# A change to a kernel

A Trainium2 kernel in raw Bass. Each change is traced through the code before it is run; then its result is given, and at the end why.

## The inputs

From the reference program:

~~~python
D_MODEL = 1024
BATCH = 1
SEQ = 1024
DEPTH = 2
N_EVEN = (DEPTH + 1) // 2
N_ODD = DEPTH // 2
HEAD_DIM = 64
EPS = 1e-6
A_WIDTH = D_MODEL // 2
A_EXPAND = 128
A_HEADS = A_WIDTH // A_EXPAND
A_HEAD_V = A_WIDTH // A_HEADS
A_CHUNK = 32
B_WIDTH = D_MODEL - A_WIDTH
B_HEADS = B_WIDTH // HEAD_DIM
DILATED_PATTERNS = ((128, 1), (512, 4), (2048, 16))
B_QBLOCK = 128
EVEN_IN = 4 * A_WIDTH + 3 * B_WIDTH
C_HEADS = D_MODEL // HEAD_DIM
C_KV_HEADS = 4
C_GROUP = C_HEADS // C_KV_HEADS
C_KV_WIDTH = C_KV_HEADS * HEAD_DIM
CMP_LEN = 32
CMP_STRIDE = 16
CMP_HIDDEN = 2 * HEAD_DIM
SLC_BLOCK = 64
SLC_TOPN = 8
SLC_QBLOCK = 32
WIN = 512
WIN_QBLOCK = 128
ODD_IN = D_MODEL + 6 * C_KV_WIDTH + 3 * C_HEADS
D_FF = -(-8 * D_MODEL // (3 * 256)) * 256
kernel_name = 'hybrid_hgrn2_dilated_nsa_trunk'
_drawn_inputs = setup_inputs
def setup_inputs(seed: int = 0) -> dict:
    key = jax.random.key(seed)
    ks = jax.random.split(key, 20)
    def nrm(k, shape, scale):
        return jax.random.normal(k, shape, jnp.float32) * scale
    def gain(k, shape):
        return 1.0 + 0.02 * jax.random.normal(k, shape, jnp.float32)
    return {
        'x': nrm(ks[0], (BATCH, SEQ, D_MODEL), 1.0),
        'attn_norm': gain(ks[1], (DEPTH, D_MODEL)),
        'ffn_norm': gain(ks[2], (DEPTH, D_MODEL)),
        'hy_w_in': nrm(ks[3], (N_EVEN, D_MODEL, EVEN_IN), D_MODEL ** -0.5),
        'hy_lb_logits': nrm(ks[4], (N_EVEN, A_WIDTH), 0.1),
        'hy_o_gain': gain(ks[5], (N_EVEN, A_WIDTH)),
        'hy_q_gain': gain(ks[6], (N_EVEN, HEAD_DIM)),
        'hy_k_gain': gain(ks[7], (N_EVEN, HEAD_DIM)),
        'hy_w_out': nrm(ks[8], (N_EVEN, D_MODEL, D_MODEL), D_MODEL ** -0.5),
        'nsa_w_in': nrm(ks[9], (N_ODD, D_MODEL, ODD_IN), D_MODEL ** -0.5),
        'nsa_q_gain': gain(ks[10], (N_ODD, HEAD_DIM)),
        'nsa_k_gain': gain(ks[11], (N_ODD, 3, HEAD_DIM)),
        'nsa_cmp_pe': nrm(ks[12], (N_ODD, 2, CMP_LEN, HEAD_DIM), 0.1),
        'nsa_cmp_w1': nrm(ks[13], (N_ODD, 2, CMP_LEN * HEAD_DIM, CMP_HIDDEN), (CMP_LEN * HEAD_DIM) ** -0.5),
        'nsa_cmp_w2': nrm(ks[14], (N_ODD, 2, CMP_HIDDEN, HEAD_DIM), CMP_HIDDEN ** -0.5),
        'nsa_w_out': nrm(ks[15], (N_ODD, D_MODEL, D_MODEL), D_MODEL ** -0.5),
        'ffn_w_gate': nrm(ks[16], (DEPTH, D_MODEL, D_FF), D_MODEL ** -0.5),
        'ffn_w_up': nrm(ks[17], (DEPTH, D_MODEL, D_FF), D_MODEL ** -0.5),
        'ffn_w_down': nrm(ks[18], (DEPTH, D_FF, D_MODEL), D_FF ** -0.5),
    }
def setup_inputs(seed=0):
    import zlib
    import numpy as np
    out = dict(_drawn_inputs(seed))
    spreads = {}
    factors = {'attn_norm': 3.107,
     'ffn_norm': 2.864,
     'hy_o_gain': 5.926,
     'hy_q_gain': 8.0,
     'hy_k_gain': 8.0,
     'nsa_q_gain': 8.0,
     'nsa_k_gain': 8.0}
    for name, (base, spread) in spreads.items():
        noise = np.random.default_rng([zlib.crc32(name.encode()), seed]).standard_normal(out[name].shape)
        drawn = base * np.exp(spread * noise) if base else spread * noise
        out[name] = __import__('jax').numpy.asarray(drawn.astype(out[name].dtype))
    for name, factor in factors.items():
        out[name] = (out[name] * factor).astype(out[name].dtype)
    return out
~~~

## The kernel

This version passes the check below. Parts that the changes do not touch are left out, as marked.

~~~python
import math
from contextlib import ExitStack
import concourse.bass as bass
import numpy as np
from concourse import mybir
F32 = mybir.dt.float32
F32R = mybir.dt.float32r
I32 = mybir.dt.int32
ALU = mybir.AluOpType
ACT = mybir.ActivationFunctionType
AX = mybir.AxisListType
P = 128
SEQ = 1024
DM = 1024
TT = SEQ // P
KD = DM // P
HD = 64
HA = HD + 2
EPS = 1e-6
NEG = -1e30
BANK = 512
A_WIDTH = DM // 2
A_HEADS = 4
B_HEADS = 8
EVEN_IN = 4 * A_WIDTH + 3 * (DM - A_WIDTH)
C_HEADS = 16
KV_HEADS = 4
GROUP = C_HEADS // KV_HEADS
KV_W = KV_HEADS * HD
ODD_IN = DM + 6 * KV_W + 3 * C_HEADS
CMP_LEN, CMP_STRIDE, CMP_HIDDEN = 32, 16, 2 * HD
N_CMP = (SEQ - CMP_LEN) // CMP_STRIDE + 1
CMP_PAD = 64
SLC = 64
N_SLC = SEQ // SLC
# ... lines 36 to 38 left out
class Stage:
# ... lines 40 to 50 left out
    def sb(self, name, shape, dt=F32):
        return self.ctx.enter_context(self.nc.sbuf_tensor(f"{self.name}_{name}", shape, dt))
    def ps(self, name, shape, dt=F32):
        return self.ctx.enter_context(self.nc.psum_tensor(f"{self.name}_{name}", shape, dt))
    def sem(self, name):
        self.sems.append(self.nc.alloc_semaphore(f"{self.name}_{name}"))
        return self.sems[-1]
# ... lines 58 to 61 left out
def mix_out_stage(nc, name, mixed, hT, w, x_sb, gain, ident, o_gain=None, o_gate=None, o_ss=None):
    a_hi, a_lo = hT
    M, H = "mixed", "next"
# ... lines 65 to 69 left out
    RW = 4
    with Stage(nc, name) as st:
        raw = st.sb("raw", [P, RW, BANK])
# ... lines 73 to 289 left out
def ffn_stage(nc, name, hT, w_gate, w_up, w_down, x_sb, out=None):
# ... lines 291 to 295 left out
    S = TT // 2
# ... lines 297 to 302 left out
    with Stage(nc, name) as st:
        raw = st.sb("raw", [P, 2, KD, P])
# ... lines 305 to 366 left out
        def _(pe):
# ... lines 368 to 381 left out
            def down(g):
                G = GROUPS[g]
# ... lines 384 to 448 left out
        def _(dve):
# ... lines 450 to 457 left out
            def add(g, p):
# ... lines 459 to 465 left out
            for f in range(NF):
# ... lines 467 to 478 left out
                for half in range(2):
                    dve.wait_ge(act_hi, f * 2 + half + 1)
                    nc.vector.tensor_tensor(a_lo[:, slot, half * HALF:(half + 1) * HALF], sg[:, half, :],
                                            a_hi[:, slot, half * HALF:(half + 1) * HALF].bitcast(F32),
                                            ALU.subtract).then_inc(act_lo, 1)
                if g is not None:
                    for n in of_group[g][R:]:
                        low_down(n)
                        _, p, k = tiles[n]
# ... lines 488 to 494 stand in the diff
    NB = BANK // P
    BLK = SEQ // D8
    CB = P // D8
    width = [D8 - s for s in range(D8)]
    off = [BLK * sum(width[:s]) for s in range(D8 + 1)]
    TINY = 2.0 ** -64
    with Stage(nc, "hg") as st:
# ... lines 502 to 513 left out
        lev2 = st.sb("lev", [P, 2, NL, SEQ])
# ... lines 515 to 532 left out
        lb_in, lb_exp, lb_step, setup = st.sem("lb_in"), st.sem("lb_exp"), st.sem("lb_step"), st.sem("setup")
# ... lines 534 to 539 left out
        cols = lambda c0: proj[:, c0:c0 + A_WIDTH].rearrange("(t p) (i x v) -> p t i x v", p=P, x=2, v=V)
        q_cols, f_cols, v_cols = cols(0), cols(A_WIDTH), cols(2 * A_WIDTH)
# ... lines 542 to 547 stand in the diff
            return w[:, :, 0, :], w[:, :, 1, :]
        def near_of(ap, s):
# ... lines 550 to 552 left out
        def _(sp):
            with nc.allow_non_contiguous_dma(reason="a bound per partition"):
                sp.dma_start(lb0[:], lb_logits.rearrange("o (h k) -> k (o h)", k=P)).then_inc(lb_in, 16)
# ... lines 556 to 558 left out
            def load_v(it, x):
                sp.dma_start(v[:, x, :, :], v_cols[:, :, bass.ds(it, 1), x, :].rearrange("p t o v -> p t (o v)")).then_inc(v_in[x], 16)
            for x in range(2):
                load_qf(0, x)
                load_v(0, x)
            with sp.Fori(1, HEADS // 2) as it:
                for x in range(2):
                    sp.wait_ge(tr_done, it * 4 + 2 * x - 2)
                    load_qf(it, x)
                    sp.wait_ge(u_done, it * (2 * TT) + (x + 1) * TT - 2 * TT)
# ... lines 569 to 574 stand in the diff
            pool.wait_ge(setup, 3)
            nc.gpsimd.memset(m_near, 1.0).then_inc(setup, 1)
            pool.wait_ge(setup, 4)
# ... lines 578 to 580 left out
            for n, h in enumerate(LEVELS):
                nc.gpsimd.memset(halves(m_lev[n], h)[1], 1.0)
            ins = nc.gpsimd.memset(state[:], 0.0)
            ins.then_inc(setup, 1)
            pool.wait_ge(setup, 5)
            for n, h in enumerate(LEVELS):
                right = halves(m_lev[n], h)[1]
                nc.gpsimd.affine_select(out=right, in_=right, compare_op=ALU.is_ge, fill=0.0, base=0,
                                        pattern=[[-2 * h, P // (2 * h)], [0, h]], channel_multiplier=1).then_inc(setup, 1)
            near_m = m_near.rearrange("p (n c) -> p n c", c=D8)
            nc.gpsimd.affine_select(out=near_m, in_=near_m, compare_op=ALU.is_ge, fill=0.0, base=0,
                                    pattern=[[-D8, CB], [0, D8]], channel_multiplier=1).then_inc(setup, 1)
            pool.wait_ge(setup, 6 + NL)
            for n, h in enumerate(LEVELS):
                right = halves(m_lev[n], h)[1]
                nc.gpsimd.affine_select(out=right, in_=right, compare_op=ALU.is_ge, fill=0.0, base=h - 1,
# ... lines 597 to 602 stand in the diff
            def body(it, last):
                for x in range(2):
# ... lines 605 to 672 left out
        def _(act):
# ... lines 674 to 698 left out
            def take(it, x, c):
# ... lines 700 to 705 left out
                nc.scalar.activation(dst[:, c, bass.ds(it, 1), x, :].rearrange("p o v -> p (o v)"),
                                     ps_o[:, 0, 0:V], ACT.Copy).then_inc(o_taken, 1)
            def chunk(it, x, c):
# ... lines 709 to 712 left out
                nc.scalar.activation(kt[:, c % 2, :], ps_k, ACT.Copy).then_inc(kt_done, 1)
                if c:
                    take(it, x, c - 1)
            heads(act, prepare, chunk, lambda it, x: take(it, x, TT - 1))
        @block.vector
# ... lines 718 to 723 stand in the diff
            nc.vector.tensor_tensor(lbs[:, 3, :], lbs[:, 1, :], lbs[:, 2, :], ALU.mult).then_inc(lb_step, 1)
            dve.wait_ge(lb_step, 3)
            nc.vector.tensor_tensor(lbs[:, 4, :], lbs[:, 3, :], lbs[:, 3, :], ALU.subtract).then_inc(lb_step, 1)
            dve.wait_ge(lb_step, 4)
            nc.vector.tensor_scalar(lbs[:, 5, :], lbs[:, 4, :], -1.0, 1.0, ALU.mult, ALU.add).then_inc(lb_step, 1)
            dve.wait_ge(lb_step, 5)
            dve.wait_ge(setup, 7 + 2 * NL)
            def prepare(it, x, part):
# ... lines 732 to 737 left out
                def level_products(n):
                    h = LEVELS[n]
                    to_left, to_right = halves(lev2[:, x, n, :], h)
                    dve.wait_ge(exp_done, head * EXPS + 3 + n)
# ... lines 742 to 747 stand in the diff
                    nc.vector.tensor_scalar(k[:], f[:], -1.0, 1.0, ALU.mult, ALU.add).then_inc(k_done, 1)
                    dve.wait_ge(k_done, head + 1)
                    nc.vector.tensor_scalar(f[:], f[:], TINY, None, ALU.max).then_inc(f_done, 1)
                elif part == 2:
                    dve.wait_ge(lf_done, head + 1)
                    nc.vector.tensor_tensor_scan(b[:], reset[:], f[:], 0.0, ALU.mult, ALU.add).then_inc(b_done, 1)
                    dve.wait_ge(b_done, head + 1)
                    b3 = b[:].rearrange("p (c t) -> p c t", t=P)
                    nc.vector.tensor_tensor(kl.rearrange("p (c t) -> p c t", t=P), b3[:, :, P - 1:P].to_broadcast([P, TT, P]), b3,
                                            ALU.subtract).then_inc(diff_done, 1)
                    for n, h in enumerate(LEVELS):
# ... lines 759 to 762 left out
                        nc.vector.tensor_tensor(to_right, right, middle, ALU.subtract).then_inc(diff_done, 1)
# ... lines 764 to 813 left out
def project_stage(nc, name, x_sb, gain, w, chunks, ident, x=None, rows=None):
    LP, LC = 32, SEQ // 32
# ... lines 816 to 819 left out
    RW, R, RT = 4, 2 * KD, 2
# ... lines 821 to 830 left out
    with Stage(nc, name) as st:
        raw = st.sb("raw", [P, RW, BANK])
# ... lines 833 to 836 left out
        hT = [st.sb(f"hT_{x}", [P, TT, KD, P], F32R) for x in ("hi", "lo")]
# ... lines 838 to 845 left out
        hi, lo = (st.sb(x, [P, RT, BANK], F32R) for x in ("hi", "lo"))
# ... lines 847 to 860 left out
        g_in, ident_set, h_ss_done, h_ms_done, h_root_done, h_rstd_done, h_done, h_tr_done, h_hi_done, h_lo_done = (
            st.sem(n) for n in ("g_in", "ident_set", "h_ss_done", "h_ms_done", "h_root_done", "h_rstd_done", "h_done", "h_tr_done",
                                "h_hi_done", "h_lo_done"))
        pos_done, rows_done, rows_hi, rows_lo, k_done, rows_out = (
# ... lines 865 to 1090 left out
        def _(dve):
            def low(m):
                cols = chunks[m // KD][1]
# ... lines 1094 to 1145 left out
            def make_rows(n):
                slopes = rows[0][n][0]
                of, hi_, lo_ = row_parts(n)
# ... lines 1149 to 1162 left out
            def rows_low(n):
                of, hi_, lo_ = row_parts(n)
# ... lines 1165 to 1175 left out
            for c in range(NC):
                scale = chunks[c][3][3] if c in jobs else 1.0
# ... lines 1178 to 1196 left out
class Branch:
    def __init__(self, kT, v, group, rows, cols, at, span, gate0=0, selected=False):
        self.kT, self.v, self.group, self.rows, self.cols, self.at = kT, v, group, rows, [c for c in cols if c is not None], at
        self.span, self.gate0, self.selected = span, gate0, selected
    def runs(self, dists):
        out = []
        for pos, d in enumerate(dists):
            if d in self.at:
                if out and out[-1][0] + out[-1][1] == pos:
                    out[-1][1] += 1
# ... lines 1207 to 1213 stand in the diff
    V1 = HD + 1
    SEL0 = HA + 2
    TOP = 96
    TC = 32
    SETS = 2
    per_head = branches[0].group == 1
    H = 2 if per_head else GROUP
    ROUNDS = n_heads // H
    units = [(hh if per_head else br, hh, br, strip) for br in range(NB) for hh in range(H) for strip in range(TT // S)]
    U = len(units)
    chunks, of_unit = [], []
    for u, (_, _, br, strip) in enumerate(units):
# ... lines 1226 to 1229 left out
    C = len(chunks)
    pieces, pieces_of = [], []
    for u, (_, _, br, strip) in enumerate(units):
        n0 = len(pieces)
        for x in range(S):
            i = strip * S + x
            k0 = max(0, i + 1 - branches[br].span)
            pieces += [(u, x, j, min(S, i + 1 - j), h) for h, j in enumerate(range(k0, i + 1, S))]
        pieces_of.append(range(n0, len(pieces)))
    M = len(pieces)
    last_of_set = [max(c for c in range(C) if units[chunks[c][0]][0] == s) + 1 for s in range(SETS)]
    last_of_head = [max(c for c in range(C) if units[chunks[c][0]][1] == h) + 1 for h in range(H)]
# ... lines 1242 to 1255 stand in the diff
        pr = st.sb("pr", [P, R, W])
        p_hi, p_lo = (st.sb(n, [P, R, W], F32R) for n in ("p_hi", "p_lo"))
        oT = st.sb("oT", [V1, 2, W])
        spent = st.sb("spent", [P, 2, W])
        rl = st.sb("rl", [P, U, S])
# ... lines 1261 to 1267 stand in the diff
        ps_t = st.ps("ps_t", [P, 1, BANK])
# ... lines 1269 to 1287 stand in the diff
            room = before[:len(before) - len(before) // 4]
            for x, m in enumerate(pieces_of[u]):
                early = room[x * len(room) // len(pieces_of[u])] - AHEAD - EARLY
                if u == 0 or (per_head and units[u][3] == 0):
                    early = of_unit[u][0] - AHEAD - EARLY - S + x * (S - 1) // S
# ... lines 1293 to 1299 left out
        def kv_of(it, s):
            b = branches[0 if per_head else s]
            vv = b.v.rearrange("(t p) (g d) -> p t g d", p=P, d=HD)
            if per_head:
                keys = [part.rearrange("(i s) r t -> i s r t", s=2)[bass.ds(it, 1), s, :, :] for part in b.kT]
                vs = vv.rearrange("p t (i s) d -> p t i s d", s=2)[:, :, bass.ds(it, 1), s, :]
            else:
                g = it
                keys = [part[bass.ds(g, 1), :, :] for part in b.kT]
                vs = vv[:, :, bass.ds(g, 1), :]
            return [x.rearrange("o r t -> (o r) t") for x in keys], vs.rearrange("p t o d -> p t (o d)")
# ... lines 1311 to 1323 left out
        def cold(it, n, depth):
            return isinstance(it, int) and it == 0 and n < depth
        split_events = {c: [s] for c, s in split_at.items()}
        @block.sync
        def _(sp):
            def q_of(it, s):
# ... lines 1330 to 1338 stand in the diff
            def load_qb(it, s):
                qv = q_of(it, s)
# ... lines 1341 to 1367 stand in the diff
                if br:
                    sp.nop(nofuse=True)
                    earlier = units.index((0, hh, 0, strip))
                    sp.wait_ge(s_done, it * C + (of_unit[earlier][-1] + 1 - back * C))
# ... lines 1372 to 1385 stand in the diff
                        load_row(it, 1, u)
                    for u in row_events.get(c - C, []):
                        load_row(it, 0, u)
                    for at, sem, done, load, s in reload:
                        if at == c:
                            sp.wait_ge(sem, it * C + done - C)
                            load(it, s)
            for c in range(C):
                for u in row_events.get(c, []):
# ... lines 1395 to 1415 stand in the diff
                pool.wait_ge(bias_done, 1)
                nc.gpsimd.affine_select(out=temp(1), in_=temp(0), compare_op=ALU.is_ge, fill=NEG, base=WIN - 1 - (SEQ - P),
# ... lines 1418 to 1431 stand in the diff
                i = strip * S + x
                if m == pieces_of[u][0] and strip == 0:
                    pe.wait_ge(qa_in[hh], (it + 1) * (16 * n_qa))
                    pe.wait_ge(ka_in[s], (it + 1) * (16 * n_ka))
                if not cold(it, m, 2):
                    pe.wait_ge(piece_done, it * M + m - 1)
                nc.tensor.matmul(ps_m[:, m % 2, 0:w * P], qa[0:TOP, hh, i * P:(i + 1) * P], ka[0:TOP, s, j * P:(j + w) * P])\
                    .then_inc(m_done, 1)
            def scores(it, c):
                u, j, i0, i1 = chunks[c]
                s, hh, br, strip = units[u]
                w = i1 - i0 + 1
                if c == of_unit[u][0]:
                    pe.wait_ge(row_in[u], (it + 1) * 64)
                    if strip == 0:
                        pe.wait_ge(qb_in[hh], (it + 1) * (16 * n_qb))
                        pe.wait_ge(kb_in[s], (it + 1) * (16 * n_kb))
# ... lines 1449 to 1458 left out
                ins.then_inc(s_done, 1)
            def values(it, c):
                u, j, i0, i1 = chunks[c]
                s, hh, br, strip = units[u]
                w = (i1 - i0 + 1) * P
                t0 = (i0 - strip * S) * P
                if c in first_of_set:
                    pe.wait_ge(v_lo_done, it * SETS + s + 1)
# ... lines 1467 to 1474 left out
            def back(it, u):
                pe.wait_ge(oT_done, it * U + u + 1)
                pe.wait_ge(o_free, it * U + u + 1)
                for n in range(S):
                    ins = nc.tensor.transpose(ps_t[:, 0, n * V1:(n + 1) * V1], oT[:, u % 2, n * P:(n + 1) * P],
                                              ident[0:V1, 0:V1])
                ins.then_inc(t_done, 1)
# ... lines 1482 to 1487 stand in the diff
                for c in range(C):
                    todo = events(maxima_at, it, c, last)
# ... lines 1490 to 1492 left out
                    for i, n in ahead(it, c + AHEAD, last):
# ... lines 1494 to 1501 left out
            rounds(pe, body)
# ... lines 1503 to 1515 stand in the diff
                if not cold(it, c, R):
                    act.wait_ge(lo_done, it * C + c - R + 1)
                nc.scalar.activation(pr[:, c % R, 0:w], ps_s[:, c % RB, 0:w], ACT.Exp).then_inc(p_done, 1)
            def high(it, c):
# ... lines 1520 to 1523 left out
                nc.scalar.activation(p_hi[:, c % R, 0:w], pr[:, c % R, 0:w], ACT.Copy).then_inc(hi_done, 1)
            def evacuate(it, u):
# ... lines 1526 to 1528 left out
                nc.scalar.activation(oT[:, u % 2, :], ps_o[:, u % 2, :], ACT.Copy).then_inc(oT_done, 1)
# ... lines 1530 to 1540 stand in the diff
            high(0, 0)
            def body(it, first, last):
# ... lines 1543 to 1551 left out
                if last:
                    evacuate(it, U - 1)
# ... lines 1554 to 1589 stand in the diff
                at = half * S + x
# ... lines 1591 to 1596 stand in the diff
                if masked:
                    dve.nop(nofuse=True)
                    rows = branches[br].rows[:, SEQ - (far + 1) * P:SEQ - (far + 1 - w) * P]
                    nc.vector.tensor_tensor_reduce(spent[:, m % 2, 0:w * P], ps_m[:, m % 2, 0:w * P], rows.bitcast(F32), 1.0, 2 * NEG,
                                                   ALU.add, ALU.max, top[:, u, at:at + 1]).then_inc(piece_done, 1)
                else:
                    nc.vector.tensor_reduce(top[:, u, at:at + 1], ps_m[:, m % 2, 0:w * P], AX.X, ALU.max).then_inc(piece_done, 1)
# ... lines 1604 to 1611 left out
            def low(it, c):
                w = (chunks[c][3] - chunks[c][2] + 1) * P
                dve.wait_ge(hi_done, it * C + c + 1)
                nc.vector.tensor_tensor(p_lo[:, c % R, 0:w], pr[:, c % R, 0:w], p_hi[:, c % R, 0:w].bitcast(F32),
                                        ALU.subtract).then_inc(lo_done, 1)
            def output(it, u):
                _, hh, br, strip = units[u]
# ... lines 1619 to 1637 left out
                nc.vector.tensor_tensor(dst, o_sb[:], dst, ALU.add)
            def split(it, s):
# ... lines 1640 to 1645 stand in the diff
            split(0, 0)
            low(0, 0)
# ... lines 1648 to 1660 left out
def compress_select_stage(nc, kvT, pe, w1, w2, k_gain, gate_cols, qT, gates, selT, mixed, ident, slopes):
    G, J = KV_HEADS, GROUP
    HALF = CMP_LEN // 2
    COLS = G * SEQ
    NW = G * CMP_PAD
# ... lines 1666 to 1669 left out
    with Stage(nc, "cmpsel") as st:
# ... lines 1671 to 1688 left out
        bias = st.sb("bias", [P, 2, C_HEADS, CMP_PAD])
# ... lines 1690 to 1694 left out
        both = st.sb("both", [P, G, 1 + CMP_PAD])
# ... lines 1696 to 1699 left out
        ps_s = st.ps("ps_s", [P, 2, 2 * BANK])
# ... lines 1701 to 1708 left out
        zeroed, kcp_done, vcp_done, slopes_set, dist_done, bias_step, bias_done, alive_set, force_set, both_set, blocks_set = (
            st.sem(x) for x in ("zeroed", "kcp_done", "vcp_done", "slopes_set", "dist_done", "bias_step", "bias_done",
                                "alive_set", "force_set", "both_set", "blocks_set"))
        s_done, biased, top1_done, e_done, link, pn_done, t_done, pt_done, o_done, o_taken = (
            st.sem(x) for x in ("s_done", "biased", "top1_done", "e_done", "link", "pn_done", "t_done", "pt_done",
                                "o_done", "o_taken"))
# ... lines 1715 to 1717 left out
        def _(sp):
            with nc.allow_non_contiguous_dma(reason="rows of 256 bytes"):
                sp.dma_start(pes[:], pe.rearrange("v (e l) d -> l v e d", e=2)).then_inc(pe_in, 16)
            for v, done in ((0, k_in), (1, v_in)):
                kv = kvT[v * G:(v + 1) * G, 0:HD, :].rearrange("g r t -> r g t")
                to = t_in[:, v, 0:COLS].rearrange("p (g t) -> p g t", g=G)
# ... lines 1724 to 1733 left out
            for n in range(2):
                tok = slice(n * BANK, (n + 1) * BANK)
                for half in range(2):
                    of = qT[:, 0:HD, tok].rearrange("(j e) r t -> e r j t", e=2)[half]
# ... lines 1738 to 1743 left out
        def _(pool):
# ... lines 1745 to 1755 left out
            nc.gpsimd.affine_select(out=alive[:], in_=alive[:], compare_op=ALU.is_ge, fill=0.0, base=-(CMP_LEN - 1),
                                    pattern=[[0, 1]], channel_multiplier=1).then_inc(alive_set, 1)
# ... lines 1758 to 1760 left out
            def make_bias(i):
                if i >= 2:
                    pool.wait_ge(biased, i - 1)
                nc.gpsimd.iota(dist_i[:, i % 2, :], pattern=[[-CMP_STRIDE, CMP_PAD]], base=i * P - (CMP_LEN - 1),
                               channel_multiplier=1).then_inc(dist_done, 1)
# ... lines 1766 to 2002 left out
def trunk(nc, x, attn_norm, ffn_norm, hy_w_in, hy_lb_logits, hy_o_gain, hy_q_gain, hy_k_gain, hy_w_out, nsa_w_in,
# ... lines 2004 to 2010 left out
    def some(parts, first, count=4):
        return [part[first:first + count, :, :] for part in parts]
    proj0 = dram("proj0", (SEQ, EVEN_IN))
    q0T, k0T = dram_parts("q0T", (B_HEADS, HA, SEQ)), dram_parts("k0T", (B_HEADS, HA, SEQ))
# ... lines 2015 to 2019 left out
    selT = dram("selT", (KV_HEADS, N_SLC, SEQ))
    with ExitStack() as whole:
        def sb(ctx, name, shape, dt=F32):
            return ctx.enter_context(nc.sbuf_tensor(name, shape, dt))
        def parts(ctx, name, shape):
            return [ctx.enter_context(nc.sbuf_tensor(f"{name}_{part}", shape, F32R)) for part in ("hi", "lo")]
        x_sb = sb(whole, "x_sb", [P, TT, DM])
        ident = sb(whole, "ident", [P, P])
        def ffn(layer, hT, out=None):
            ffn_stage(nc, f"ffn{layer}", hT, ffn_w_gate[layer, :, :], ffn_w_up[layer, :, :], ffn_w_down[layer, :, :], x_sb, out)
        def mixed_of(ctx, name):
            at = nc.sbuf_base
            mixed = sb(ctx, f"{name}_mixed", [P, TT, DM])
            return mixed, nc.alloc_sbuf_tensor_at(f"{name}_hi", [P, TT, KD, P], F32R, offset=at)
        def natural(col, function=ACT.Copy):
            return (col, BANK, (0, BANK, proj0[:, col:col + BANK], function), None)
        at = 4 * A_WIDTH
        project_stage(nc, "in0", x_sb, attn_norm[0, :], hy_w_in[0, :, :], [
            natural(0, ACT.Silu), natural(3 * BANK, ACT.Silu), natural(BANK, ACT.Sigmoid), natural(2 * BANK),
            (at, BANK, None, (0, B_HEADS, hy_q_gain[0, :], HD ** -0.5, None, q0T)),
            (at + BANK, BANK, None, (0, B_HEADS, hy_k_gain[0, :], 1.0, None, k0T)), natural(at + 2 * BANK)], ident, x,
            ([(slopes(B_HEADS, 0, B_HEADS), q0T), (slopes(C_HEADS, 0, C_HEADS), q1T_parts)], [k0T, k1T]))
# ... lines 2042 to 2053 stand in the diff
            ffn(0, hT)
        def queries(n):
            return (n * BANK, BANK, None, (0, 8, nsa_q_gain[0, :], HD ** -0.5, q1T[8 * n:8 * n + 8, :, :],
                                           some(q1T_parts, 8 * n, 8)))
        def keys_values(n):
            col = DM + 2 * KV_W + n * BANK
            return (col, BANK, (KV_W, KV_W, proj1[:, col + KV_W:col + BANK], ACT.Copy),
# ... lines 2061 to 2065 left out
        with ExitStack() as c:
            mixed, hi = mixed_of(c, "m1")
            with ExitStack() as c2:
                gates = sb(c2, "gates", [P, TT, 3 * C_HEADS])
# ... lines 2070 to 2097 left out
~~~

## The check

Each version is built for the chip and then run in the instruction-level simulator with its race detector on. The run must end, and the outputs must be finite and agree with the reference within bounds. A version can fail by a data race, a semaphore race, a deadlock, NaN or inf, wrong values, a read of memory that it has not written, or a refusal by the build. The simulator fills memory that was never written with NaN and refuses most reads of bytes that still belong to an earlier tile.

## Change 1, to the kernel above

~~~diff
--- before.py
+++ after.py
@@ -488,7 +488,7 @@
                         if p and k == 1:
                             add(g, p - 1)
                     add(g, len(PASSES) - 1)
-def hgrn_stage(nc, proj, lb_logits, mixed, o_ss, ident):
+def hgrn_stage(nc, proj, lb_logits, mixed, o_ss, ident, dilated):
     HEADS, V, D8 = A_HEADS, A_WIDTH // A_HEADS, 4
     LEVELS = (64, 32, 16, 8, 4)
     NL = len(LEVELS)
@@ -542,6 +542,9 @@
         DIFFS = 1 + NL + 1
         EXPS = 1 + DIFFS
         PRODUCTS = 2 + NL + 1
+        iota_done, bias_step, bias_made = (st.sem(n) for n in ("iota_done", "bias_step", "bias_made"))
+        reach = ((128, 1), (512, 4), (2048, 16))
+        d, bias_a = lev2[:, 1, 0, :].bitcast(I32), lev2[:, 1, 1, :]
         block = st.block()
         def halves(ap, h):
             w = ap.rearrange("p (n x h) -> p n x h", x=2, h=h)
@@ -569,6 +572,7 @@
                     load_v(it, x)
         @block.gpsimd
         def _(pool):
+            nc.gpsimd.iota(d, pattern=[[-1, SEQ]], base=SEQ - P, channel_multiplier=1).then_inc(iota_done, 1)
             nc.gpsimd.memset(reset[:], 1.0).then_inc(setup, 1)
             nc.gpsimd.memset(pick[:], 0.0).then_inc(setup, 1)
             nc.gpsimd.memset(m_all[:], 0.0).then_inc(setup, 1)
@@ -597,6 +601,9 @@
                                         pattern=[[2 * h, P // (2 * h)], [0, h]], channel_multiplier=-1).then_inc(setup, 1)
             nc.gpsimd.affine_select(out=near_m, in_=near_m, compare_op=ALU.is_ge, fill=0.0, base=D8 - 1,
                                     pattern=[[D8, CB], [0, D8]], channel_multiplier=-1).then_inc(setup, 1)
+            pool.wait_ge(bias_step, 15)
+            nc.gpsimd.affine_select(out=dilated[:], in_=bias_a, compare_op=ALU.is_ge, fill=NEG, base=SEQ - P,
+                                    pattern=[[-1, SEQ]], channel_multiplier=1).then_inc(bias_made, 1)
         def heads(eng, prepare, chunk, tail):
             for part in range(TT):
                 prepare(0, 0, part)
@@ -718,6 +725,28 @@
         def _(dve):
             dve.wait_ge(lb_in, 16)
             nc.vector.tensor_tensor(lbs[:, 0, :], lb0[:], lb0[:], ALU.subtract).then_inc(lb_step, 1)
+            df, c, r, within = lev2[:, 1, 2, :], lev2[:, 1, 3, :], lev2[:, 1, 4, :].bitcast(I32), lev2[:, 1, 4, :]
+            dve.wait_ge(iota_done, 1)
+            nc.vector.tensor_copy(df, d).then_inc(bias_step, 1)
+            dve.wait_ge(bias_step, 1)
+            nc.vector.tensor_scalar(c, df, float(reach[0][0]), None, ALU.is_le).then_inc(bias_step, 1)
+            for n, (reached, dilation) in enumerate(reach[1:]):
+                at = 2 + 4 * n
+                nc.vector.tensor_scalar(r, d, dilation - 1, None, ALU.bitwise_and).then_inc(bias_step, 1)
+                dve.wait_ge(bias_step, at + 1)
+                nc.vector.tensor_scalar(bias_a, r, 0.0, None, ALU.is_equal).then_inc(bias_step, 1)
+                dve.wait_ge(bias_step, at + 2)
+                nc.vector.scalar_tensor_tensor(within, df, float(reached), bias_a, ALU.is_le, ALU.mult).then_inc(bias_step, 1)
+                dve.wait_ge(bias_step, at + 3)
+                nc.vector.tensor_tensor(c, c, within, ALU.add).then_inc(bias_step, 1)
+                dve.wait_ge(bias_step, at + 4)
+            nc.vector.tensor_scalar(bias_a, c, 0.0, NEG, ALU.is_equal, ALU.mult).then_inc(bias_step, 1)
+            for n, count in enumerate((2, 3)):
+                at = 11 + 2 * n
+                nc.vector.tensor_scalar(within, c, float(count), math.log(count), ALU.is_equal, ALU.mult).then_inc(bias_step, 1)
+                dve.wait_ge(bias_step, at + 1)
+                nc.vector.tensor_tensor(bias_a, bias_a, within, ALU.add).then_inc(bias_step, 1)
+                dve.wait_ge(bias_step, at + 2)
             dve.wait_ge(lb_exp, 1)
             nc.vector.reciprocal(lbs[:, 2, :], lbs[:, 1, :]).then_inc(lb_step, 1)
             dve.wait_ge(lb_step, 2)
@@ -742,6 +771,8 @@
                     nc.vector.tensor_tensor(to_left, to_left, halves(k[:], h)[0], ALU.mult)
                     nc.vector.tensor_tensor(to_right, to_right, halves(q[:], h)[1], ALU.mult).then_inc(g_done, 1)
                 if part == 0:
+                    if x:
+                        dve.wait_ge(bias_made, 1)
                     dve.wait_ge(tr_done, head * 2 + 1)
                     nc.vector.tensor_scalar(f[:], flat, one_lb, lb, ALU.mult, ALU.add).then_inc(f_done, 1)
                     dve.wait_ge(f_done, head * 2 + 1)
@@ -1207,7 +1238,7 @@
                 else:
                     out.append([pos, 1])
         return out
-def attention_stage(nc, name, n_heads, qT, branches, mixed, col0, ident, gates=None, selT=None):
+def attention_stage(nc, name, n_heads, qT, branches, mixed, col0, ident, gates=None, selT=None, raw=None):
     NB = len(branches)
     S = 4
     W = S * P
@@ -1242,14 +1273,14 @@
     AHEAD, EARLY = (4, 2) if per_head else (5, 3)
     R = 6
     RB = 3
-    n_qa, n_qb, n_ka, n_kb = 2 + (selT is not None), 2, 2, 2
+    n_qa, n_qb, n_ka, n_kb = 3 + (selT is not None), 2, 3, 2
     links = 1 if gates is None else 2
     with Stage(nc, name) as st:
         qa, qb = (st.sb(n, [P, H, SEQ], F32R) for n in ("qa", "qb"))
         ka, kb = (st.sb(n, [P, SETS, SEQ], F32R) for n in ("ka", "kb"))
         v_raw = st.sb("v_raw", [P, SETS, TT, HD])
         v_hi, v_lo = (st.sb(n, [P, SETS, TT, V1], F32R) for n in ("v_hi", "v_lo"))
-        base = st.sb("base", [P, SEQ])
+        base = None if raw is not None else st.sb("base", [P, SEQ])
         ident_r = st.sb("ident_r", [P, P], F32R)
         top = st.sb("top", [P, U, TC])
         turned = st.sb("turned", [P, U, TC])
@@ -1261,7 +1292,6 @@
         sc = st.sb("sc", [P, U, S])
         o_sb = st.sb("o", [P, S, HD])
         dilated = gates is None
-        more = st.sb("more", [P, 3, SEQ]) if dilated else None
         ps_m = st.ps("ps_m", [P, 2, BANK])
         ps_s = st.ps("ps_s", [P, RB, BANK])
         ps_o = st.ps("ps_o", [V1, 2, BANK])
@@ -1269,19 +1299,23 @@
         qa_in, qb_in = ([st.sem(f"{x}_in{h}") for h in range(H)] for x in ("qa", "qb"))
         ka_in, kb_in = ([st.sem(f"{x}_in{s}") for s in range(SETS)] for x in ("ka", "kb"))
         v_in = [st.sem(f"v_in{s}") for s in range(SETS)]
-        bias_step, bias_done, bias_tr, cols_hi, cols_done, iota_done = (
-            st.sem(n) for n in ("bias_step", "bias_done", "bias_tr", "cols_hi", "cols_done", "iota_done"))
+        bias_step, bias_done, bias_tr, cols_hi, cols_done = (
+            st.sem(n) for n in ("bias_step", "bias_done", "bias_tr", "cols_hi", "cols_done"))
         row_in = [st.sem(f"row_in{u}") for u in range(U)]
+        rows_done, qa_set, ka_set = (st.sem(n) for n in ("rows_done", "qa_set", "ka_set"))
+        KA_SET = 1 + sum(b.selected for b in branches)
         block_row, setup, m_done, piece_done, top_done, turned_done, s_done, p_done, hi_done, lo_done, pv_done, v_hi_done = (
             st.sem(n) for n in ("block_row", "setup", "m_done", "piece_done", "top_done", "turned_done", "s_done", "p_done", "hi_done",
                                 "lo_done", "pv_done", "v_hi_done"))
         v_lo_done, oT_done, t_done, step, o_free = (st.sem(n) for n in ("v_lo_done", "oT_done", "t_done", "step", "o_free"))
         block = st.block()
         def temp(n):
+            if dilated:
+                return raw[:]
             return pr[:, 2 * n:2 * n + 2, :].rearrange("p a b -> p (a b)")
-        bias_tr_of = [ps_s[:, 0:2, :].rearrange("p a b -> p (a b)"), ps_m[:].rearrange("p a b -> p (a b)")]
+        tr_of = [(n, d) for n, b in enumerate(branches) for d in b.at]
+        tr_flat = ps_s[:, 0:2, :].rearrange("p a b -> p (a b)")
         NBIAS = 1 if dilated else 2
-        reach = ((128, 1), (512, 4), (2048, 16))
         maxima_at = {step: [] for step in range(-C, C)}
         for u in range(U):
             before = of_unit[u - 1]
@@ -1330,9 +1364,12 @@
                 return [part.rearrange("(i s) r t -> i s r t", s=H)[bass.ds(it, 1), s, :, :].rearrange("o r t -> (o r) t")
                         for part in qT]
             def load_qa(it, s):
+                sp.dma_start(qa[0:HD, s, :].bitcast(F32), q_of(it, s)[0][0:HD, :]).then_inc(qa_in[s], 16)
+            def load_q_rows(it, s):
                 qv = q_of(it, s)
-                for to, of in ((qa[0:HA, s, :], qv[0]), (qa[HA:HA + 2, s, :], qv[1][HD:HA, :])):
-                    sp.dma_start(to.bitcast(F32), of).then_inc(qa_in[s], 16)
+                for n in range(2):
+                    at = HD + 2 * n
+                    sp.dma_start(qa[at:at + 2, s, :].bitcast(F32), qv[n][HD:HA, :]).then_inc(qa_in[s], 16)
                 if selT is not None:
                     blocks = selT[bass.ds(it, 1), :, :].rearrange("o r t -> (o r) t")
                     sp.dma_start(qa[SEL0:SEL0 + N_SLC, s, :].bitcast(F32), blocks).then_inc(qa_in[s], 16)
@@ -1341,27 +1378,28 @@
                 for to, of in ((qb[0:HD, s, :], qv[1][0:HD, :]), (qb[HD:P, s, :], qv[0][0:HD, :])):
                     sp.dma_start(to.bitcast(F32), of).then_inc(qb_in[s], 16)
             def load_ka(it, s):
+                sp.dma_start(ka[0:HD, s, :].bitcast(F32), kv_of(it, s)[0][0][0:HD, :]).then_inc(ka_in[s], 16)
+            def load_k_rows(it, s):
                 hi = kv_of(it, s)[0][0]
-                for to, of in ((ka[0:HA, s, :], hi), (ka[HA:HA + 2, s, :], hi[HD:HA, :])):
-                    sp.dma_start(to.bitcast(F32), of).then_inc(ka_in[s], 16)
+                for n in range(2):
+                    at = HD + 2 * n
+                    sp.dma_start(ka[at:at + 2, s, :].bitcast(F32), hi[HD:HA, :]).then_inc(ka_in[s], 16)
             def load_kb(it, s):
                 hi, lo = kv_of(it, s)[0]
                 for to, of in ((kb[0:HD, s, :], hi), (kb[HD:P, s, :], lo)):
                     sp.dma_start(to.bitcast(F32), of[0:HD, :]).then_inc(kb_in[s], 16)
             def load_v(it, s):
                 sp.dma_start(v_raw[:, s, :, :], kv_of(it, s)[1]).then_inc(v_in[s], 16)
-            load_qb(0, 0)
-            load_kb(0, 0)
-            sp.wait_ge(setup, 7)
-            for s in range(H):
+            for s in range(SETS):
                 load_qa(0, s)
-                if s < SETS:
-                    load_ka(0, s)
-                    load_v(0, s)
-                if s:
-                    load_qb(0, s)
-                    if s < SETS:
-                        load_kb(0, s)
+                load_ka(0, s)
+                sp.wait_ge(qa_set, s + 1)
+                sp.wait_ge(ka_set, KA_SET)
+                load_q_rows(0, s)
+                load_k_rows(0, s)
+                load_qb(0, s)
+                load_kb(0, s)
+                load_v(0, s)
             def load_row(it, back, u):
                 _, hh, br, strip = units[u]
                 sp.wait_ge(turned_done, it * U + (u + 1 - back * U))
@@ -1372,14 +1410,20 @@
                 to = qa[TOP:TOP + 1, hh, strip * W:(strip + 1) * W].rearrange("o (x c) -> o x c", c=P)
                 for b in range(0, P, TC):
                     sp.dma_start(to[:, :, b:b + TC].bitcast(F32), turned[b:b + S, u, :]).then_inc(row_in[u], 16)
-            reload = [(last_of_set[s] - AHEAD, s_done, last_of_set[s], load_ka, s) for s in range(SETS)]
-            reload += [(last_of_head[h] - AHEAD, s_done, last_of_head[h], load_qa, h) for h in range(H)]
+            reload = [(last_of_set[s] - AHEAD, s_done, last_of_set[s], load, s) for s in range(SETS) for load in (load_ka, load_k_rows)]
+            reload += [(last_of_head[h] - AHEAD, s_done, last_of_head[h], load, h) for h in range(H) for load in (load_qa, load_q_rows)]
             reload += [(last_of_set[s] - AHEAD, s_done, last_of_set[s], load_kb, s) for s in range(SETS)]
             reload += [(last_of_head[h] - AHEAD, s_done, last_of_head[h], load_qb, h) for h in range(H)]
             reload += [(min(last_of_set[s], C - 1), pv_done, last_of_set[s], load_v, s) for s in range(SETS)]
+            load_row(0, 0, 0)
+            for s in range(SETS, H):
+                load_qa(0, s)
+                load_q_rows(0, s)
+                load_qb(0, s)
             for c in range(-C, 0):
                 for u in row_events.get(c, []):
-                    load_row(0, 0, u)
+                    if u:
+                        load_row(0, 0, u)
             with sp.Fori(1, ROUNDS) as it:
                 for c in range(C):
                     for u in row_events.get(c, []):
@@ -1395,21 +1439,15 @@
                     load_row(ROUNDS, 1, u)
         @block.gpsimd
         def _(pool):
-            if dilated:
-                nc.gpsimd.iota(temp(1).bitcast(I32), pattern=[[-1, SEQ]], base=SEQ - P, channel_multiplier=1).then_inc(iota_done, 1)
-            nc.gpsimd.memset(base[:], 1.0).then_inc(block_row, 1)
-            pool.wait_ge(block_row, 1)
-            nc.gpsimd.affine_select(out=base[:], in_=base[:], compare_op=ALU.is_ge, fill=0.0, base=SLC * SEL0,
-                                    pattern=[[1, SEQ]], channel_multiplier=-SLC).then_inc(block_row, 1)
-            pool.wait_ge(block_row, 2)
-            nc.gpsimd.affine_select(out=base[:], in_=base[:], compare_op=ALU.is_ge, fill=0.0, base=SLC - 1 - SLC * SEL0,
-                                    pattern=[[-1, SEQ]], channel_multiplier=SLC).then_inc(block_row, 1)
-            if dilated:
-                pool.wait_ge(bias_step, 15)
-                nc.gpsimd.affine_select(out=temp(0), in_=more[:, 0, :], compare_op=ALU.is_ge, fill=NEG, base=SEQ - P,
-                                        pattern=[[-1, SEQ]], channel_multiplier=1).then_inc(bias_done, 1)
-            else:
+            if not dilated:
+                nc.gpsimd.memset(base[:], 1.0).then_inc(block_row, 1)
                 nc.gpsimd.memset(temp(0), 0.0).then_inc(bias_step, 1)
+                pool.wait_ge(block_row, 1)
+                nc.gpsimd.affine_select(out=base[:], in_=base[:], compare_op=ALU.is_ge, fill=0.0, base=SLC * SEL0,
+                                        pattern=[[1, SEQ]], channel_multiplier=-SLC).then_inc(block_row, 1)
+                pool.wait_ge(block_row, 2)
+                nc.gpsimd.affine_select(out=base[:], in_=base[:], compare_op=ALU.is_ge, fill=0.0, base=SLC - 1 - SLC * SEL0,
+                                        pattern=[[-1, SEQ]], channel_multiplier=SLC).then_inc(block_row, 1)
                 pool.wait_ge(bias_step, 1)
                 nc.gpsimd.affine_select(out=temp(0), in_=temp(0), compare_op=ALU.is_ge, fill=NEG, base=SEQ - P,
                                         pattern=[[-1, SEQ]], channel_multiplier=1).then_inc(bias_done, 1)
@@ -1418,14 +1456,11 @@
                                         pattern=[[1, SEQ]], channel_multiplier=-1).then_inc(bias_done, 1)
         @block.tensor
         def _(pe):
-            for n in range(NBIAS):
-                pe.wait_ge(bias_done, n + 1)
-                for d in range(TT):
-                    at = SEQ - (d + 1) * P
-                    ins = nc.tensor.transpose(bias_tr_of[n][:, d * P:(d + 1) * P], temp(n)[:, at:at + P], ident[:])
-                ins.then_inc(bias_tr, 1)
-            pe.wait_ge(setup, 7)
-            pe.wait_ge(cols_done, NBIAS)
+            for y, (n, d) in enumerate(tr_of):
+                if not dilated:
+                    pe.wait_ge(bias_done, n + 1)
+                at = SEQ - (d + 1) * P
+                nc.tensor.transpose(tr_flat[:, y * P:(y + 1) * P], temp(n)[:, at:at + P], ident[:]).then_inc(bias_tr, 1)
             def maxima(it, m):
                 u, x, j, w, _ = pieces[m]
                 s, hh, br, strip = units[u]
@@ -1482,6 +1517,9 @@
             for c in range(-C, 0):
                 for m in maxima_at[c]:
                     maxima(0, m)
+                if c + AHEAD == 0:
+                    pe.wait_ge(setup, 3)
+                    pe.wait_ge(cols_done, 1 if dilated else len(tr_of))
                 if c + AHEAD >= 0:
                     scores(0, c + AHEAD)
             def body(it, first, last):
@@ -1503,13 +1541,6 @@
         @block.scalar
         def _(act):
             nc.scalar.activation(ident_r[:], ident[:], ACT.Copy).then_inc(setup, 1)
-            act.wait_ge(block_row, 3)
-            for s in range(SETS):
-                zero = 1.0 if branches[0 if per_head else s].selected else 0.0
-                nc.scalar.activation(ka[HD:P, s, :], base[HD:P, :], ACT.Copy, scale=zero).then_inc(setup, 1)
-            act.wait_ge(setup, 5)
-            for s in range(SETS):
-                nc.scalar.activation(ka[TOP:TOP + 1, s, :], base[TOP:TOP + 1, :], ACT.Copy, scale=0.0, bias=-1.0).then_inc(setup, 1)
             def exps(it, c):
                 w = (chunks[c][3] - chunks[c][2] + 1) * P
                 act.wait_ge(s_done, it * C + c + 1)
@@ -1530,11 +1561,23 @@
             def split(it, s):
                 act.wait_ge(v_in[s], it * 16 + 16)
                 nc.scalar.activation(v_hi[:, s, :, 0:HD], v_raw[:, s, :, :], ACT.Copy).then_inc(v_hi_done, 1)
+            if not dilated:
+                act.wait_ge(block_row, 3)
+                act.wait_ge(ka_set, 1)
+                for s in range(SETS):
+                    if branches[s].selected:
+                        nc.scalar.activation(ka[HD:TOP, s, :], base[HD:TOP, :], ACT.Copy).then_inc(ka_set, 1)
             for n in range(NBIAS):
-                act.wait_ge(bias_done, n + 1)
-                nc.scalar.activation(branches[n].rows[:], temp(n), ACT.Copy)
-                act.wait_ge(bias_tr, n + 1)
-                nc.scalar.activation(branches[n].cols[0][:], bias_tr_of[n], ACT.Copy).then_inc(cols_hi if dilated else cols_done, 1)
+                if not dilated:
+                    act.wait_ge(bias_done, n + 1)
+                nc.scalar.activation(branches[n].rows[:], temp(n), ACT.Copy).then_inc(rows_done, 1)
+            if dilated:
+                act.wait_ge(bias_tr, len(tr_of))
+                nc.scalar.activation(branches[0].cols[0][:], tr_flat, ACT.Copy).then_inc(cols_hi, 1)
+            else:
+                for y, (n, d) in enumerate(tr_of):
+                    act.wait_ge(bias_tr, y + 1)
+                    nc.scalar.activation(branches[n].cols[0][:, d * P:(d + 1) * P], tr_flat[:, y * P:(y + 1) * P], ACT.Copy)                        .then_inc(cols_done, 1)
             split(0, 0)
             for c in range(3):
                 exps(0, c)
@@ -1554,36 +1597,18 @@
             rounds(act, body)
         @block.vector
         def _(dve):
-            nc.vector.memset(qa[HD:P, :, :].bitcast(F32), 0.0).then_inc(setup, 1)
+            nc.vector.memset(ka[HD:P, :, :].bitcast(F32), 0.0).then_inc(ka_set, 1)
+            nc.vector.memset(qa[HD:P, 0, :].bitcast(F32), 0.0).then_inc(qa_set, 1)
+            nc.vector.memset(qa[HD:P, 1:, :].bitcast(F32), 0.0).then_inc(qa_set, 1)
+            dve.wait_ge(ka_set, 1)
+            nc.vector.memset(ka[TOP:TOP + 1, :, :].bitcast(F32), -1.0).then_inc(setup, 1)
             nc.vector.memset(top[:], 0.0).then_inc(setup, 1)
             for to, value in ((v_hi, 1.0), (v_lo, 0.0)):
                 nc.vector.memset(to[:, :, :, HD:V1].bitcast(F32), value)
             nc.vector.memset(o_sb[:], 0.0).then_inc(o_free, 1)
             if dilated:
-                d, df, a, b, c, r = (temp(1).bitcast(I32), temp(2), more[:, 0, :], more[:, 1, :], more[:, 2, :], more[:, 1, :].bitcast(I32))
-                dve.wait_ge(iota_done, 1)
-                nc.vector.tensor_copy(df, d).then_inc(bias_step, 1)
-                dve.wait_ge(bias_step, 1)
-                nc.vector.tensor_scalar(c, df, float(reach[0][0]), None, ALU.is_le).then_inc(bias_step, 1)
-                for n, (reached, dilation) in enumerate(reach[1:]):
-                    at = 2 + 4 * n
-                    nc.vector.tensor_scalar(r, d, dilation - 1, None, ALU.bitwise_and).then_inc(bias_step, 1)
-                    dve.wait_ge(bias_step, at + 1)
-                    nc.vector.tensor_scalar(a, r, 0.0, None, ALU.is_equal).then_inc(bias_step, 1)
-                    dve.wait_ge(bias_step, at + 2)
-                    nc.vector.scalar_tensor_tensor(b, df, float(reached), a, ALU.is_le, ALU.mult).then_inc(bias_step, 1)
-                    dve.wait_ge(bias_step, at + 3)
-                    nc.vector.tensor_tensor(c, c, b, ALU.add).then_inc(bias_step, 1)
-                    dve.wait_ge(bias_step, at + 4)
-                nc.vector.tensor_scalar(a, c, 0.0, NEG, ALU.is_equal, ALU.mult).then_inc(bias_step, 1)
-                for n, count in enumerate((2, 3)):
-                    at = 11 + 2 * n
-                    nc.vector.tensor_scalar(b, c, float(count), math.log(count), ALU.is_equal, ALU.mult).then_inc(bias_step, 1)
-                    dve.wait_ge(bias_step, at + 1)
-                    nc.vector.tensor_tensor(a, a, b, ALU.add).then_inc(bias_step, 1)
-                    dve.wait_ge(bias_step, at + 2)
                 dve.wait_ge(cols_hi, 1)
-                nc.vector.tensor_tensor(branches[0].cols[1][:], bias_tr_of[0], branches[0].cols[0][:].bitcast(F32), ALU.subtract)\
+                nc.vector.tensor_tensor(branches[0].cols[1][:], tr_flat, branches[0].cols[0][:].bitcast(F32), ALU.subtract)\
                     .then_inc(cols_done, 1)
             def maximum(it, m):
                 u, x, j, w, half = pieces[m]
@@ -1591,6 +1616,8 @@
                 _, _, br, strip = units[u]
                 far = strip * S + x - j
                 masked = branches[br].runs([far - y for y in range(w)])
+                if isinstance(it, int) and it == 0 and (m == 0 or units[pieces[m - 1][0]][2] != br):
+                    dve.wait_ge(rows_done, br + 1)
                 if masked and not cold(it, m, 2):
                     dve.wait_ge(piece_done, it * M + m - 1)
                 dve.wait_ge(m_done, it * M + m + 1)
@@ -1640,6 +1667,7 @@
                 dve.wait_ge(v_hi_done, it * SETS + s + 1)
                 nc.vector.tensor_tensor(v_lo[:, s, :, 0:HD], v_raw[:, s, :, :], v_hi[:, s, :, 0:HD].bitcast(F32),
                                         ALU.subtract).then_inc(v_lo_done, 1)
+            dve.wait_ge(setup, 3)
             for c in range(-C, 0):
                 for m in maxima_at[c]:
                     maximum(0, m)
@@ -2042,12 +2070,13 @@
         with ExitStack() as c:
             mixed, hi = mixed_of(c, "m0")
             o_ss = sb(c, "o_ss", [P, TT, A_HEADS])
-            hgrn_stage(nc, proj0, hy_lb_logits, mixed, o_ss, ident)
+            dil_raw = sb(c, "dil_raw", [P, SEQ])
+            hgrn_stage(nc, proj0, hy_lb_logits, mixed, o_ss, ident, dil_raw)
             with ExitStack() as c2:
                 rows, cols = sb(c2, "dil_rows", [P, SEQ], F32R), parts(c2, "dil_cols", [P, SEQ])
                 at = 4 * A_WIDTH + 2 * B_HEADS * HD
                 dilated = Branch(k0T, proj0[:, at:at + B_HEADS * HD], 1, rows, cols, range(TT), TT)
-                attention_stage(nc, "at0", B_HEADS, q0T, [dilated], mixed, A_WIDTH, ident)
+                attention_stage(nc, "at0", B_HEADS, q0T, [dilated], mixed, A_WIDTH, ident, raw=dil_raw)
             hT = [hi, sb(c, "m0_lo", [P, TT, KD, P], F32R)]
             mix_out_stage(nc, "out0", mixed, hT, hy_w_out[0, :, :], x_sb, ffn_norm[0, :], ident, hy_o_gain[0, :],
                           proj0[:, 3 * A_WIDTH:4 * A_WIDTH], o_ss)
~~~

### Trace

1. Hunks in order.
   - `hgrn_stage` gains `dilated`, three semaphores, and scratch views in `lev2[:, 1, 0..4, :]`.
   - Pool there gains an iota and a last affine_select into `dilated`. DVE gains the bias chain and a wait on `bias_made` in part 0 of x=1.
   - `attention_stage` gains `raw`, drops `more`, and drops `base` when `raw` is given. `n_qa` and `n_ka` grow by one. Semaphores `rows_done`, `qa_set`, `ka_set` are new, and transposes go through `tr_of`/`tr_flat` (two banks of `ps_s`).
   - SP splits its loads into data and rows, reorders the prologue and moves `load_row(0, 0, 0)` forward.
   - Pool, PE, ACT and DVE prologues are reworked. `setup` is awaited at 3 instead of 7.
   - `trunk` allocates `dil_raw`, 4096 bytes per partition.

2. Bias chain counts. The copy makes `bias_step` 1, and `c` makes it 2. The loop at `at = 2` gives 3, 4, 5, 6, and at `at = 6` gives 7 to 10. `bias_a` makes 11. The count loop at 11 gives 12 and 13, at 13 gives 14 and 15. Pool's `pool.wait_ge(bias_step, 15)` meets the last of these. Every increment is DVE's.

3. Does the chain read anything stale or overwrite a live view? `r` and `within` share slot 4. `r` is read by the is_equal, awaited by `dve.wait_ge(bias_step, at + 2)` before `within` is written. `c` is complete before `bias_a` reads it (10), and each `within` is awaited before its add. The Trainium skill's VectorE page warns that same-engine read-after-write is not safe without a semaphore; here each such pair has one. `df` reads `d` after `iota_done` 1. Slots 0 to 4 fit NL = 5.

4. Can the hgrn prologue cycle? Pool's setup increments all precede its wait for 15. DVE runs the chain before it waits for `setup`, needing from Pool only `iota_done`, which Pool's first instruction gives. No cycle there.

5. Is the scratch still live when x=1 starts? The printed DVE code writes `lev2[:, x, n, :]` in part 2, after `if x: dve.wait_ge(bias_made, 1)` in part 0 of the same head. ACT's exponentials use the differences DVE makes later. The definitions in lines 502 to 513, where another view might be taken, are left out. On the printed order the scratch is consumed first. In the loop the semaphore remains at 1, so the wait passes.

6. `dil_raw` is written whole by the affine_select, 128 by 1024, in the earlier stage, and read in "at0" by PE and ACT through `temp`. The stage's closing code is left out, but stages already hand `mixed` over in this way. Each operand read is SBUF fp32. The total space for hg, out0 and ffn0, now 4 KiB larger, cannot be formed; at0 loses 16 KiB net of its own tensors.

7. Load counts. `load_qa` adds 16 and `load_q_rows` adds 32 (48 with selT): 48 or 64, equal to `16 * n_qa` with 3 or 4. `load_ka` and `load_k_rows` add 48 = `16 * n_ka`. Rows 64-65 hold hi and 66-67 lo for q, and hi twice for k, as before. Reloads list both loads, at the same step and wait, so later rounds also add 48 or 64.

8. Do memsets race with the loads? `load_qa` and `load_ka` touch partitions 0 to 63; memsets start at 64. Row loads follow `sp.wait_ge(qa_set, s + 1)`: 1 for head 0, 2 for the rest, both increments on DVE in order. `ka_set` reaches 1 in at0 and `KA_SET` is 1. With a selected branch, ACT waits for `ka_set` 1, copies rows 64 to 95 and raises it; SP waits for that total. DVE's -1 row is partition 96, disjoint from ACT's copy, and after its own wait for 1. Rows 64 to 67 of `base` are zero under the second select (p = 67 gives -1 - t) and are overwritten by the row loads.

9. Removed `pe.wait_ge(setup, 7)`: what now orders maxima? They read `[0:TOP]`, and `qa_in`/`ka_in` at full value follow SP's waits on the memsets. Row 96 and `ident_r` serve scores, after `pe.wait_ge(setup, 3)`: one from ACT, two from DVE, three in all. DVE waits for the same 3 before writing `top`.

10. Prologue deadlock? `load_row(0, 0, 0)` waits for `turned_done` 1 before heads 2 and 3 are loaded. Unit 0 needs only head 0 and set 0, already loaded. Its maxima come first in `pieces`; `scores(0, 0)` needs row 0, issued at that point. DVE's `rows_done` wait needs ACT's row copies, which precede ACT's `split(0, 0)`. In at0, DVE waits for `cols_hi`, ACT for 8 transposes, PE for nothing. The skip `if u:` prevents a second load of row 0.

11. `rows_done` in the second branch: `units[pieces[m - 1][0]][2] != br` fires once, waiting for 2, which ACT gives in its prologue.

12. PSUM. At0 has 8 distances, 8 * 128 = 1024 columns, two banks. ACT waits for all 8, DVE for ACT, and PE's scores for `cols_done` 1. For the other use, ACT waits `bias_tr` at `y + 1` only, so it may read one slice while PE transposes the next into the same bank. Is that a conflict? The columns are disjoint, but the skill's PSUM page says the bank and quadrant count, not the address. Nothing printed orders that ACT read against PE's transpose y + 1. ACT first makes the 1024-wide copy of the last branch's rows after `bias_done` 2, the same event that releases PE's last transposes, so overlap is not certain. The `at` lists of those branches are in left-out lines, so the number of transposes and the slots per bank are unknown, including whether they fit 1024 columns.

13. `temp` in `pr` for that stage: PE's reads end at the last `bias_tr`, which ACT awaits before `exps` overwrites `pr`. Pool's second select only reads `temp(0)`. Closed.

14. Weighing. Counts, scratch reuse, loads and prologue order all close. The riskiest new access is the per-slice read of `tr_flat` beside later transposes in the same bank: addresses are disjoint and `act.wait_ge(bias_tr, y + 1)` orders each slice's own data, while bank separation rests only on the time of the row copies. That leaves a data race as the main alternative, then space in the stages that now hold `dil_raw`. The forecast is a pass.

Verdict before the run: it passes the check (chance of passing: 66 in 100).

### Result

The version failed with a data race.

~~~text
PsumBankConflict: PSUM bank conflict (core 0): PE WRITE(at1_ps_s) and the earlier Activation READ(at1_ps_s) both use PSUM bank 2, partitions 0-31, and nothing orders them: the earlier instruction is Activation instruction #1200 and engine PE is only synchronized with Activation instructions through #1195.
Prior Instruction I-21491 : ACT Activation wait:S[at1_bias_tr]>=1 out=[dt.float32r@causal_cols_set:[[1024, 128], [1, 128]]] in=[dt.float32@at1_ps_s_set:[[1536, 128], [1, 128]], 0, 1, 0] func=ActivationFunctionType.Copy  update:S[at1_cols_done]++1
Current Instruction I-17869 :  PE Matmult wait:S[at1_bias_done]>=2 out=[dt.float32@at1_ps_s_set+128:[[1536, 128], [1, 128]]] in=[dt.float32@ident_set:[[128, 128], [1, 128]], dt.float32@at1_pr_set+1920:[[3072, 128], [1, 128]]] start_tensor_calc=True stop_tensor_calc=True is_transpose=True tile_size=(128, 128) tile_position=(0, 0)  update:S[at1_bias_tr]++1
~~~

## Trying a fix

Step 12 found it: `act.wait_ge(bias_tr, y + 1)` releases Activation's read of slice 0 at count 1, while PE's transpose into `at1_ps_s_set+128`, waiting only for `at1_bias_done` 2, writes bank 2 too. Waiting for `len(tr_of)` puts every read after every transpose, as at0 does.

~~~diff
--- before.py
+++ after.py
@@ -1577,5 +1577,5 @@
             else:
                 for y, (n, d) in enumerate(tr_of):
-                    act.wait_ge(bias_tr, y + 1)
+                    act.wait_ge(bias_tr, len(tr_of))
                     nc.scalar.activation(branches[n].cols[0][:, d * P:(d + 1) * P], tr_flat[:, y * P:(y + 1) * P], ACT.Copy)                        .then_inc(cols_done, 1)
             split(0, 0)
~~~

PE makes `len(tr_of)` increments of `bias_tr` and its transposes wait only for Pool's `bias_done`, so Activation's longer wait closes no cycle. PE's scores still wait for all of `cols_done` before they write those banks again. No count or space changes. The failure came in at1, so the earlier stages have likely run clean; what remains is a second fault later in at1, in its row loads or reloads, which the conflict hid. Chance of passing: 88 in 100.

The patched version passed the check.

The run confirms that nothing else in the check was hidden behind this fault; the patched version was not run on a chip. The patch cures the fault: each of Activation's column copies now waits for all `len(tr_of)` transposes, and the next scores wait for `cols_done`. It gives up the overlap of these copies with later transposes, which within one bank was the fault itself. At0 already waited for its whole count.

## Why change 1 failed

The deciding rule is that two engines' accesses to one PSUM bank and quadrant need an order even where their columns are disjoint; the Trainium skill's PSUM page states it. Before the change, ACT waited for all eight transposes of an n, and `bias_tr_of` sent n = 1 to `ps_m`, away from the banks of `ps_s` that ACT was reading.

On a chip, that page says, a TensorE write that overlaps a ScalarE read of one bank and quadrant raises an error, and the reader mostly gets wrong data.

The trace in hindsight. Step 12 reached the exact pair, asked the right question and cited the right rule, then let it go: "the same event that releases PE's last transposes, so overlap is not certain". It took ACT's wide row copy as if its duration could stand for an order. A duration orders nothing, and the step had already written that "Nothing printed orders" the two accesses.

The unknown `at` lists did not matter for this: whatever they hold beyond one distance for each of two branches, y = 0 and y = 1 sit in columns 0 to 255 of one 512-column bank. Step 14 then demoted the fault to an alternative, although no wait orders the pair. The patched version supplies that wait. The counts in steps 2, 7 and 9 hold.

To carry over. When a change makes a PSUM evacuation finer, so that one engine reads slice y while TensorE goes on to slice y + 1, compute the bank and the quadrants of each slice. Where the read and a later write share both, look for a wait that holds TensorE back until the read is done, or holds the read until TensorE has finished with that bank; disjoint columns and likely timing do not order the pair.
